# A change to a kernel

A Trainium2 kernel in raw Bass. Each change is traced through the code before it is run; then its result is given, and at the end why.

## The inputs

From the reference program:

~~~python
D_MODEL = 1024
BATCH = 1
SEQ = 512
DEPTH = 1
DEC_BATCH = 8
DEC_SEQ = 8
PAST_LEN = 2048
PAGE_SIZE = 128
N_HEADS = 8
HEAD_DIM = 64
N_KV_HEADS = 2
Q_PER_KV = N_HEADS // N_KV_HEADS
ATTN_WIDTH = N_HEADS * HEAD_DIM
CMP_BLOCK = 64
TOP_K_BLOCKS = 16
WINDOW = 512
WIN_QBLK = 128
SLC_QBLK = 32
FORCE_SCORE = 1.0e4
POOL_WIDTH = D_MODEL - ATTN_WIDTH
POOL_WINDOWS = (2, 4, 8, 16)
N_POOL_GROUPS = len(POOL_WINDOWS)
POOL_GROUP_WIDTH = POOL_WIDTH // N_POOL_GROUPS
POOL_BUF = max(POOL_WINDOWS) - 1
KV_COLS = 2 * N_KV_HEADS * HEAD_DIM
GATE_COLS = 3 * N_HEADS
IN_COLS = ATTN_WIDTH + 3 * KV_COLS + GATE_COLS + POOL_WIDTH
N_EXPERT_GROUPS = 4
EXPERTS_PER_GROUP = 4
N_EXPERTS = N_EXPERT_GROUPS * EXPERTS_PER_GROUP
D_EXPERT = 512
TOP_K_EXPERTS = 2
EPS = 1e-6
NEG = -1e30
kernel_name = 'hymba_nsa_pool_hmoe_step'
~~~

The reference program's inputs, by name, type and shape:

~~~text
x_prompt: float32 [1, 512, 1024]
x_sample: float32 [8, 8, 1024]
cache_cmp_kv: float32 [160, 128, 2, 2, 64]
cache_slc_kv: float32 [160, 128, 2, 2, 64]
state_win_kv: float32 [8, 512, 2, 2, 64]
state_pool: float32 [8, 15, 512]
page_table: int32 [8, 16]
norm1_g: float32 [1024]
w_in: float32 [1024, 1816]
q_norm_g: float32 [64]
k_norm_cmp_g: float32 [64]
k_norm_slc_g: float32 [64]
k_norm_win_g: float32 [64]
cmp_pos_emb: float32 [64, 64]
w_cmp_k: float32 [64, 64, 64]
w_cmp_v: float32 [64, 64, 64]
pool_w: float32 [4, 128, 128]
pool_scale: float32 [512]
w_out: float32 [1024, 1024]
norm2_g: float32 [1024]
w_router_group: float32 [1024, 4]
w_router_expert: float32 [1024, 16]
w_gate: float32 [16, 1024, 512]
w_up: float32 [16, 1024, 512]
w_down: float32 [16, 512, 1024]
~~~

## The kernel

This version passes the check below. Parts that the changes do not touch are left out, as marked.

~~~python
from contextlib import ExitStack
import concourse.bass as bass
import numpy as np
from concourse import mybir
F32 = mybir.dt.float32
I32 = mybir.dt.int32
ACT = mybir.ActivationFunctionType
ALU = mybir.AluOpType
X = mybir.AxisListType.X
P = 128
D = 1024
KC = D // P
SEQ, DB, DS, PAST = 512, 8, 8, 2048
NS = DB * DS
NT = SEQ + NS
TILES = 5
ROWS = [P, P, P, P, NS]
H, HD, KVH, G = 8, 64, 2, 4
PAGES = PAST // P
NPAGES = DB * PAGES
HALF_PAGES = PAGES // 2
NBS = PAST // 64
NBP = SEQ // 64
# ... lines 24 to 28 left out
NE, NG, EPG, DE = 16, 4, 4, 512
# ... lines 30 to 32 left out
SEATS = 96
BERTH = P - SEATS
TRIO = SEATS // BERTH
NJ = NE // (TRIO + 1) * TRIO
FIRST = NE * SEATS
# ... lines 38 to 49 stand in the diff
SIDE = 67
SLOTS = 2 * SIDE
BESIDE = 2 * (SIDE - 1)
NBALL = NPAGES * 2 + NBP
# ... lines 54 to 60 left out
         ("row", P), ("tile", TILES), ("valid", TILES), ("own", H), ("quad", 1)]
def place(h):
    return h % G * KVH + h // G
def routed_at(step):
    return ROUTING.index(step) + 1
def spread(ap, axis, n):
    shape = list(ap.shape)
    shape[axis] = n
# ... lines 69 to 86 left out
def after(m, j):
    return product_order().index((m, j)) + 1
# ... lines 89 to 96 left out
def place_loads():
    idle = [(0, i, s) for i, s in enumerate((2, 3, 4, 5, 1, 0, 6, 7))]
    placed, uses = {}, [0] * 8
    for n, (e, m, done) in enumerate(matrix_loads()):
        idle.sort()
        after, _, slot = idle.pop(0)
# ... lines 103 to 125 left out
DVE_MEAN, DVE_INVERSE, DVE_KEYS, DVE_TURN, DVE_PROMPT, DVE_LOGITS, DVE_PROBS, DVE_SCORE = 1, 2, 4, 4, 5, 7, 9, 11
DVE_PC, DVE_PC_MAX, DVE_PC_SLOPE, DVE_PC_SUM, DVE_PC_SHARE, DVE_MASK, DVE_VALUES, DVE_OWN = 11, 13, 14, 16, 17, 18, 21, 24
ACT_ROOT, ACT_EXP, ACT_PC_EXP, ACT_VALUES, ACT_TURNED = 1, 8, 15, 25, 26
def psum_plan():
    plan, used, nxt = {}, [0] * 8, [0]
    def add(name, bank=None, pool=8):
        if bank is None:
            bank = nxt[0] % pool
# ... lines 134 to 217 left out
        for half in range(2):
# ... lines 219 to 239 left out
def hybrid_step(nc, a, out, scratch):
    with ExitStack() as ctx:
        def sb(name, shape, dt=F32):
            return ctx.enter_context(nc.sbuf_tensor(name, shape, dt))
        def sem(name):
            return ctx.enter_context(nc.semaphore(name))
        def sems(name, n):
            return [sem(f"{name}{i}") for i in range(n)]
        bank = [ctx.enter_context(nc.psum_tensor(f"bank{i}", [P, 512], F32)) for i in range(8)]
        EXPERT_BANKS = (bank[0], bank[1]), (bank[2], bank[3]), (bank[7], bank[3]), bank[4], (bank[5], bank[6])
# ... lines 250 to 267 left out
        def view(t, o, *shape):
            n = int(np.prod(shape))
            v = t[:, o:o + n]
            if len(shape) == 2:
                v = v.rearrange("p (a b) -> p a b", b=shape[1])
            if len(shape) == 3:
                v = v.rearrange("p (a b c) -> p a b c", b=shape[1], c=shape[2])
            return v
        arena = sb("arena", [P, 6 * 4096])
        proj = sb("proj", [P, TILES, COLS])
        xh = sb("xh", [P, TILES, D])
# ... lines 279 to 284 left out
        kTw = sb("kTw", [P, NT])
        KCT = sb("KCT", [P, NBALL])
        VC = sb("VC", [P, 2, P])
# ... lines 288 to 296 left out
        st = sb("st", [P, 96])
        posc = sb("posc", [P, 2])
        kpb = sb("kpb", [P, KVH * NBP])
        ident, ones, upper, gsum, eones = (mats[:, i, :] for i in range(5))
        table, at = {}, 0
# ... lines 302 to 309 left out
        pflat = proj[:, :, :].rearrange("p a b -> p (a b)")
# ... lines 311 to 334 left out
        def chunk_free(eng, r, d):
# ... lines 336 to 340 left out
            else:
                eng.wait_ge(chunk_used, n + 1)
# ... lines 343 to 381 left out
        n2 = [view(qflat, i * D, D) for i in range(2)]
# ... lines 383 to 392 left out
        pair16 = view(kTw, 96, 2, TILES * NE).rearrange("p k (i e) -> p k i e", e=NE)
        pos, ex = (view(kTw, 256 + i * 10, 2, TILES) for i in range(2))
# ... lines 395 to 402 stand in the diff
        r1 = [view(kTw, 480 + i * 5, TILES) for i in range(10)]
        gates1 = sb("gates1", [P, 2, TILES])
        gates2 = sb("gates2", [P, 2, TILES])
        inside = sb("inside", [P, 2, TILES])
        row_i = sb("row_i", [P, 2, 2, TILES], I32)
        slot_i = sb("slot_i", [P, 2, TILES], I32)
        tokid = sb("tokid", [P, TILES], I32)
        idx = sb("idx", [P, NE], I32)
        idx_of_quads = sb("idx_of_quads", [P, QUADS, NJ], I32)
        chosen = view(kTw, 0, TILES + 1, NE)
        blocks = lambda t, n: [t[:, i * P:(i + 1) * P] for i in range(n)]
        picks = blocks(shares[:, :, :].rearrange("p a b -> p (a b)"), 4) + blocks(second[:, :, :].rearrange("p a b -> p (a b)"), 4) \
            + blocks(qTs[:, :, :].rearrange("p a b -> p (a b)"), 2)
# ... lines 416 to 421 stand in the diff
        wslot.append(view(amT[:, :, :].rearrange("p a b -> p (a b)"), 0, 4096))
        wslot.append(view(queries_bias, 0, 4096))
        placed = place_loads()
        xg = [view(pflat, i * D, D) for i in range(2)]
        def chunk_of(row, k):
            return row.rearrange("p (q k) -> p k q", k=KC)[:, k, :]
        def normed(i):
            return n2[i % 2] if i < TILES - 1 else xg[0]
        xgT = [view(pflat, (2 + i) * D, KC, P) for i in range(TRIO)]
        sg = [view(pflat, 5 * D + i * DE, DE) for i in range(TRIO)]
        heT = [view(pflat, 5 * D + (TRIO + i) * DE, DE // P, P) for i in range(2)]
        ytok = [view(pflat, 5 * D + (TRIO + 2) * DE, D), view(queries, 0, D)]
        over_yb = [expert_area(3 * 4096 + k * D, D) for k in range(2)]
        over_idx = sb("over_idx", [P, 1], I32)
        passed = sb("passed", [1, 1], I32)
# ... lines 437 to 443 stand in the diff
        ld_half = sem("first_quarter_of_w_in_loaded")
        ld_c0 = sem("identity_loaded")
# ... lines 446 to 459 left out
        st_out = sem("outputs_stored")
        st_res = sem("results_stored")
# ... lines 462 to 508 left out
        ld_w = sems("expert_matrix_loaded", 8)
        product = sem("expert_product_done")
        down_half = sem("half_of_down_done")
# ... lines 512 to 525 stand in the diff
        o_w = sem("more_matrices_loaded")
        o_x = sem("more_transposed")
        o_xc = sem("more_copied")
# ... lines 529 to 536 left out
        o_yl = sem("more_rows_gathered")
# ... lines 538 to 540 left out
        scattered = sem("tokens_scattered")
        quads_ready = sem("lanes_of_quads_ready")
        blocks_turned = sem("blocks_of_gathered_turned")
# ... lines 544 to 551 stand in the diff
            return k if half == 0 else HALF_PAGES + (k + 1) % HALF_PAGES
        def second_page(half, k):
# ... lines 554 to 560 left out
        def key_buffer_free(eng, t, j):
            n = 10 * t + j - 8
            if n >= 0:
                t0, j0 = n // 10, n % 10
                for name in [("win_s", t0)] if j0 >= 8 else [("slc_s", t0, j0 // 4, half) for half in range(2)]:
                    filled(eng, name)
# ... lines 567 to 572 stand in the diff
            def load_x(i, signal):
                src = a["x_prompt"][0, i * P:(i + 1) * P, :] if i < 4 else a["x_sample"].rearrange("b q d -> (b q) d")
                sp.dma_start(xh[0:ROWS[i], i, :], src).then_inc(signal, 16)
                if i == 4 and signal is ld_x[4]:
                    sp.dma_start(xh[NS:P, i, :], src).then_inc(signal, 16)
            load_x(0, ld_x[0])
            sp.dma_start(ident, a["c_mats"][:, 0, :]).then_inc(ld_c0, 16)
# ... lines 580 to 640 left out
            def store(dst, src, signal=st_out):
                sp.dma_start(dst, src).then_inc(signal, 16)
# ... lines 643 to 692 left out
            for t in range(2, PAIRS):
                filled(sp, ("slc_k", t - 2, 1, 1, 1))
                load_slc(2 * t, 0, 1)
                if t == 2:
# ... lines 697 to 699 left out
                    sp.wait_ge(st_out, 16 * N_OUT)
# ... lines 701 to 720 left out
            def load_matrix(e, m, after):
                slot = placed[e, m][0]
                if m < 2:
                    dst = wslot[slot].rearrange("p (k f) -> p k f", k=KC)
                    src = (a["w_gate"], a["w_up"])[m][e].rearrange("(p k) f -> p k f", p=P)
                else:
                    dst = wslot[slot].rearrange("p (k f) -> p k f", k=DE // P)
                    src = a["w_down"][e].rearrange("(k p) f -> p k f", p=P)
                if after:
                    sp.wait_ge(product, after)
                sp.dma_start(dst, src).then_inc(ld_w[slot], 16)
# ... lines 732 to 739 left out
            with sp.If(crowded(sp)):
                sp.wait_ge(product, after(2, NJ - 1))
                sp.wait_ge(early_added, 1)
                with sp.Fori(0, NE) as e:
                    sp.wait_ge(o_p, e * MORE)
                    for j in range(3):
                        if j < 2:
                            dst = wslot[j].rearrange("p (k f) -> p k f", k=KC)
                            src = (a["w_gate"], a["w_up"])[j][bass.ds(e, 1), :, :].rearrange("a (p k) f -> p (a k) f", p=P)
                        else:
# ... lines 750 to 761 stand in the diff
            def xT(i):
                n = ROWS[i]
# ... lines 764 to 796 left out
            def compress(r, d):
# ... lines 798 to 805 left out
                for par in range(2):
                    rows = slice(64 * par, 64 * par + 64)
# ... lines 808 to 862 left out
            def beside(u):
# ... lines 864 to 867 left out
                if u == PE_LOGITS:
# ... lines 869 to 871 left out
                    for t in range(PAIRS):
                        for s in range(2):
                            b = 2 * t + s
                            for h in range(KVH):
                                rows, q = slice(64 * h, 64 * h + 64), rows_of(s, h)
# ... lines 877 to 923 left out
            def p_scores(u):
# ... lines 925 to 927 left out
                for k in range(KVH):
                    rows = slice(64 * k, 64 * k + 64)
# ... lines 930 to 977 left out
            def scores_of(t, name, keys_at, n):
                opened(pe, name)
                for s in range(2):
                    for h in range(KVH):
                        rows, q = slice(64 * h, 64 * h + 64), rows_of(s, h)
# ... lines 983 to 1185 left out
                last = pe.matmul(ps("idx")[:, 0:NJ], picks[n], tok_at[:, k, i, :], start=n == 0, stop=n == 2 * TILES - 1)
            written(last, "idx")
            more = crowded(pe)
# ... lines 1189 to 1197 left out
            BG, BU, BX, BH, BY = EXPERT_BANKS
# ... lines 1199 to 1211 left out
            def both(j, m, dst, rows, c, start, stop):
                own, shared = (wslot[placed[e, m][0]][:, c] for e in experts_of(j))
                for q in range(TRIO + 1):
                    part = slice(BERTH * q, BERTH * (q + 1))
                    ins = pe.matmul(dst[part, :], rows[:, part], own if q < TRIO else shared, start=start, stop=stop)
                return ins
            def gate_product(j, between):
                pe.wait_ge(xgt_ready, 2 * j + 1 if j < BY_PE else BY_PE + j + 1)
                loaded(j, 0)
                if j >= 2:
                    pe.wait_ge(sg_ready, j - 1)
# ... lines 1223 to 1228 left out
                ins.then_inc(product, 1)
            def up_product(j, between):
# ... lines 1231 to 1233 left out
                for k in range(KC):
                    if k == KC // 2:
                        between()
                    ins = both(j, 1, BU[j % 2][:, :], xgT[j % TRIO][:, k, :], slice(k * DE, (k + 1) * DE), k == 0, k == KC - 1)
                ins.then_inc(product, 1)
            def hidden_T(j):
                pe.wait_ge(he_ready, j + 1)
# ... lines 1241 to 1247 stand in the diff
            def down_product(j, between):
                loaded(j, 2)
                pe.wait_ge(ht_taken, j + 1)
                for half in range(2):
# ... lines 1252 to 1255 left out
                    for k in range(DE // P):
                        c = k * D + half * 512
                        ins = both(j, 2, BY[half][:, :], heT[j % 2][:, k, :], slice(c, c + 512), k == 0, k == DE // P - 1)
# ... lines 1259 to 1265 stand in the diff
            for n, (m, j) in enumerate(order):
# ... lines 1267 to 1272 stand in the diff
                    hidden_T(NJ - 1)
                (gate_product, up_product, down_product)[m](j, between)
            with pe.If(more):
                pe.wait_ge(y_taken, 2 * NJ)
                with pe.Fori(0, NE) as e:
                    with pe.Fori(0, MORE) as t:
# ... lines 1279 to 1291 left out
                        for k in range(DE // P):
                            ins = pe.transpose(BH[:, k * P:(k + 1) * P], sg[0][:, k * P:(k + 1) * P], ident)
                        ins.then_inc(o_ht, 1)
                        pe.wait_ge(o_hc, n + 1)
                        for half in range(2):
                            for k in range(DE // P):
                                c = k * D + half * 512
# ... lines 1299 to 1313 stand in the diff
                filled(sc, name)
                return sc.activation(dst, ps(name)[:, :].rearrange("p (k t) -> p k t", k=4)[:, :, 0:n], ACT.Copy)
            sc.dma_start(g1[:, :], a["norm1_g"].rearrange("(k p) -> p k", p=P), allow_slow_non_contiguous=True).then_inc(ld_g1, 16)
            sc.wait_ge(cleared, 2)
            for i in range(TILES):
# ... lines 1319 to 1321 left out
                sc.activation(view(pflat, 0, D), xh[:, i, :], ACT.Square, accum_out=st[:, i:i + 1]).then_inc(act_sq, 1)
            sc.wait_ge(ms_ready, 1)
            sc.activation(st[:, 16:21], st[:, 8:13], ACT.Sqrt).then_inc(rt_ready, 1)
            sc.wait_ge(ms_ready, 2)
            for c in range(4):
                for i in range(TILES):
                    n = ROWS[i]
                    if (c * TILES + i) % 2 == 0:
                        filled(sc, ("in", c, i))
                        for q in range(2 if i == 4 else 0):
                            r = slice(NS * q, NS * q + NS)
                            last = sc.activation(proj[0:NS, 4, c * WC + q * WH:c * WC + (q + 1) * WH], ps(("in", c, 4))[r, 0:WH], ACT.Copy,
                                                 scale=rstd[r, 0, 4:5])
                        if i < 4:
                            last = sc.activation(proj[0:n, i, c * WC:(c + 1) * WC], ps(("in", c, i))[0:n, 0:WC], ACT.Copy,
                                                 scale=rstd[0:n, 0, i:i + 1])
                        read(last, ("in", c, i))
                if c == 2:
# ... lines 1340 to 1347 left out
                    sc.activation(gate[:, :, :], proj[:, :, CGATE:CGATE + 24], ACT.Exp, scale=-1.0).then_inc(g_exp, 1)
# ... lines 1349 to 1355 left out
            for i in range(TILES):
                n = ROWS[i]
                dst = qT[:, :, i * P:(i + 1) * P] if i < 4 else qTs[:, :, :]
                read(copy4(("qT", i), dst, n), ("qT", i))
            pairs = prompt_pairs()
            def p_exp(u):
# ... lines 1362 to 1364 left out
                for k in range(KVH):
# ... lines 1366 to 1368 left out
                    sc.activation(z, z, ACT.Exp, bias=st[:, m:m + 1], scale=-1.0, accum_out=st[:, d:d + 1]).then_inc(p_e, 1)
            for u in range(AHEAD):
                p_exp(u)
            for u in range(NP + 3):
# ... lines 1373 to 1383 left out
                if w is not None:
# ... lines 1385 to 1388 left out
                    sc.activation(shares[:, :, :], spread(d.rearrange("p (h a) -> p h a", a=1), 2, HD), ACT.Copy).then_inc(p_g, 1)
                w = fourth_at(u, 5)
                if w is not None:
# ... lines 1392 to 1396 left out
                    dst = amT[:, 0:4, i * P:(i + 1) * P] if b == 0 else second[:, :, :]
# ... lines 1398 to 1414 left out
                for r, d in compress_steps(u + 1):
                    if r == 1 and d % 4 == 3:
                        sc.wait_ge(regrouped, regrouped_at(0, HD - 1) + 1)
                        chunk_free(sc, r, d)
                        sc.activation(chunk_out(r, d), chunk_in(d), ACT.Copy).then_inc(by_scalar, 1)
            def exponentials(t):
                d = 72 + 2 * (t % 2)
                sc.wait_ge(s_z, t + 1)
                sc.activation(S[t % 2], S[t % 2], ACT.Exp, bias=st[:, 80:81], scale=-1.0, accum_out=st[:, d:d + 1]).then_inc(s_e, 1)
                sc.wait_ge(w_z, t + 1)
                sc.activation(SN[t % 2], SN[t % 2], ACT.Exp, bias=st[:, 81:82], scale=-1.0, accum_out=st[:, d + 1:d + 2]).then_inc(w_e, 1)
# ... lines 1426 to 1461 left out
            for i in range(TILES):
                n = ROWS[i]
                if i == 4:
# ... lines 1465 to 1467 left out
                    sc.sem_inc(h_moved, 1)
# ... lines 1469 to 1471 left out
                sc.activation(proj[0:n, 0:2, CU:CU + 512], xh[0:n, i, :].rearrange("p (k c) -> p k c", k=2), ACT.Square,
                              accum_out=st[0:n, 8 + i:9 + i]).then_inc(h_sq, 1)
                sc.wait_ge(h_ms, i + 1)
                sc.activation(st[0:n, 16 + i:17 + i], st[0:n, 24 + i:25 + i], ACT.Sqrt).then_inc(h_rt, 1)
# ... lines 1476 to 1481 left out
                sc.dma_start(scratch["n2"][i * P:i * P + n, :], normed(i)[0:n, :]).then_inc(n_stored[i % 2], 16)
            sc.wait_ge(routed, routed_at("exponents"))
# ... lines 1484 to 1486 left out
            def gate_taken(j):
                if j >= TRIO:
                    sc.wait_ge(ht_full, j - TRIO + 1)
                sc.wait_ge(product, after(0, j))
                sc.activation(sg[j % TRIO], BG[j % 2][:, :], ACT.Silu).then_inc(sg_ready, 1)
            def down_taken(j):
                if j >= 2:
                    sc.wait_ge(st_y[j % 2], j // 2 * 32)
                for half in range(2):
                    sc.wait_ge((down_half, product)[half], (j + 1, after(2, j))[half])
                    sc.activation(ytok[j % 2][:, half * 512:(half + 1) * 512], BY[half][:, :], ACT.Copy).then_inc(y_taken, 1)
                    if j + 1 < NJ:
                        c = slice(half * 512, (half + 1) * 512)
                        sc.wait_ge(y_taken, j * 2 + half + 1)
                        sc.dma_start(scratch["y"].rearrange("(r j) d -> r j d", j=NJ - 1)[0:P, j, c], ytok[j % 2][:, c])\
# ... lines 1502 to 1507 stand in the diff
                    down_taken(j)
            with sc.If(more):
                with sc.Fori(0, NE) as e:
                    with sc.Fori(0, MORE) as t:
# ... lines 1512 to 1520 left out
                        for half in range(2):
                            sc.activation(more_rows[:, half * 512:(half + 1) * 512], BY[half][:, :], ACT.Copy).then_inc(o_y, 1)
                        sc.wait_ge(o_y, n * 2 + 2)
                        dst = scratch["more_y"].rearrange("(r e) d -> r e d", e=NE)[bass.ds(t * P, P), bass.ds(e, 1), :]
                        sc.dma_start(dst, more_rows.rearrange("p (a d) -> p a d", a=1)).then_inc(o_st, 16)
        @block.vector
        def _(ve):
            steps = [0]
            def link(ins):
                steps[0] += 1
                ins.then_inc(dve, 1)
                ve.wait_ge(dve, steps[0])
# ... lines 1533 to 1545 left out
            ve.tensor_scalar(st[:, 8:13], st[:, 0:5], 1.0 / D, EPS, ALU.mult, ALU.add).then_inc(ms_ready, 1)
            ve.wait_ge(rt_ready, 1)
            ve.reciprocal(rstd[:, 0, :], st[:, 16:21]).then_inc(ms_ready, 1)
# ... lines 1549 to 1594 left out
            def raw(r):
                for par in range(2):
# ... lines 1597 to 1599 left out
                    for g in range(2):
                        rows = slice(64 * g, 64 * g + 64)
# ... lines 1602 to 1612 left out
            ve.wait_ge(dve, steps[0])
# ... lines 1614 to 1618 left out
            def turned(src, dst, prompt_at, signal, halves=range(2)):
                s4 = src.rearrange("p (g n h) -> p g n h", g=2, h=2)
                pages_at = dst[:, 0:DB * NBS].rearrange("p (g n r) -> p g n r", g=2, r=2)
                for h in halves:
                    for par in range(2):
                        at, of = slice(64 * h, 64 * h + 64), slice(64 * par, 64 * par + 64)
                        ve.tensor_copy(pages_at[at, :, :, par], s4[of, :, 0:NPAGES // 2, h]).then_inc(signal, 1)
                        blocks = s4[of, :, NPAGES // 2:SIDE - 1, h].rearrange("p (a g) n -> p a g n", a=1)
                        to = prompt_at.rearrange("p (a g n r) -> p a g n r", g=2, n=2, r=2)[at, :, :, :, par]
                        ve.tensor_copy(to, spread(blocks, 1, to.shape[1])).then_inc(signal, 1)
            def queries_of_sample(part):
                taken(ve, ("qT", 4))
                for h, half in share([(h, half) for h in range(KVH) for half in range(2)], AHEAD, part):
                    dst = queries[64 * half:64 * half + 64, 0:PAIRS * P].rearrange("p (b k g q) -> p k g b q", k=KVH, g=G, q=DS)[:, h]
# ... lines 1633 to 1637 left out
            def beside(u):
# ... lines 1639 to 1643 left out
                if DVE_INVERSE <= u < DVE_INVERSE + 2:
                    ve.wait_ge(kc_rt, 1)
                    part = slice((u - DVE_INVERSE) * BESIDE, (u - DVE_INVERSE + 1) * BESIDE)
# ... lines 1647 to 1709 left out
                if u == DVE_OWN:
                    filled(ve, "vcT")
                    rows = slice(0, H * NBP)
# ... lines 1713 to 1912 left out
            for i in range(TILES):
# ... lines 1914 to 1920 left out
                def inverse_root():
                    ve.wait_ge(h_sq, i + 1)
                    ve.tensor_scalar(st[0:n, 24 + i:25 + i], st[0:n, 8 + i:9 + i], 1.0 / D, EPS, ALU.mult, ALU.add).then_inc(h_ms, 1)
                    ve.wait_ge(h_rt, i + 1)
                    ve.reciprocal(rstd[0:n, 1, i:i + 1], st[0:n, 16 + i:17 + i]).then_inc(n_ready, 1)
# ... lines 1926 to 1981 left out
            for i in range(TILES):
                for k in range(2):
                    ve.tensor_scalar(picks[2 * i + k], table["row"], row[:, k, i:i + 1], None, ALU.is_equal).then_inc(picks_ready, 1)
# ... lines 1985 to 1987 left out
            ve.sem_inc(routed, 1)
            filled(ve, "idx")
            ve.tensor_copy(idx[:, 0:NJ], ps("idx")[:, 0:NJ]).then_inc(routed, 1)
            ve.tensor_copy(last_token, ps("idx")[:, NJ - 1:NJ])
            read(ve.tensor_copy(seats, ps("idx")[:, 0:NJ]), "idx")
# ... lines 1993 to 1996 left out
            ve.tensor_tensor(r1[6], top[:, 1, :], top[:, 0, :], ALU.subtract).then_inc(routed, 1)
# ... lines 1998 to 2001 left out
            ve.sem_inc(routed, 1)
# ... lines 2003 to 2011 left out
            ve.sem_inc(routed, 1)
            BG, BU, BX, BH, BY = EXPERT_BANKS
# ... lines 2014 to 2018 left out
            def turned_rows(j):
                ve.wait_ge(xg_ld[j % 2], 16 + (j // 2) * QUADS * 16)
                if j >= TRIO:
                    ve.wait_ge(product, after(1, j - TRIO))
                x = xgT[j % TRIO]
                for q in range(QUADS):
                    ve.transpose(x[:, :, q * LANES:(q + 1) * LANES], xg[j % 2][:, q * QD:(q + 1) * QD].rearrange("p (i k) -> p k i", k=KC))\
                        .then_inc(blocks_turned, 1)
# ... lines 2027 to 2033 stand in the diff
                ve.wait_ge(ht_full, j + 1)
# ... lines 2035 to 2052 stand in the diff
            link(ve.scalar_tensor_tensor(slot_f, pos, float(NE), which, ALU.mult, ALU.add))
            link(ve.tensor_copy(slot_i[:, :, :], slot_f))
# ... lines 2055 to 2072 stand in the diff
            for n, (m, j) in enumerate(order):
                if n + 1 < len(order) and order[n + 1][0] == 2:
                    if m == 1 and order[n + 1][1] == j:
                        gathered_rows(0)
                        hidden(j)
                        hidden_taken(j)
                        continue
# ... lines 2080 to 2091 stand in the diff
                        ve.wait_ge(o_x, n + 1)
                        ve.tensor_tensor(xgT[0][:, 4:8, :], BX[1][:, :].rearrange("p (k t) -> p k t", k=4), bc(g2_rows[:, 4:8], P), ALU.mult)\
                            .then_inc(o_xc, 1)
# ... lines 2095 to 2098 left out
                        ve.tensor_copy(heT[0], BH[:, :].rearrange("p (k t) -> p k t", k=4)).then_inc(o_hc, 1)
                for i in range(TILES):
                    m = ROWS[i]
                    ve.wait_ge(o_yl, 32 * (i + 1))
                    for k in range(2):
# ... lines 2104 to 2114 stand in the diff
            def alone(ins, signal):
                n = counts[id(signal)] = counts.get(id(signal), 0) + 1
                ins.then_inc(signal, 1)
                po.wait_ge(signal, n)
            alone(po.memset(st[:, :], 0.0), cleared)
# ... lines 2120 to 2141 left out
            def store_windows(b):
                po.wait_ge(ld_win_state[b % 4], 16 * (b // 4 + 1))
                dst = out["new_win_kv_sample"][b].rearrange("q c h d -> q (c h d)")
                po.dma_start(dst[0:120, :], wst[b % 4][8:P, 0, :]).then_inc(st_win[b % 4], 16)
                po.dma_start(dst[120:504, :].rearrange("(n p) c -> p n c", p=P), wst[b % 4][:, 1:4, :]).then_inc(st_win[b % 4], 16)
# ... lines 2147 to 2208 left out
            po.wait_ge(routed, routed_at("indices"))
            po.wait_ge(n_stored[0], 48)
            po.wait_ge(n_stored[1], 32)
            for j in range(BY_PE):
                po.indirect_dma_start(xg[j % 2], None, scratch["n2"], bass.IndirectOffsetOnAxis(idx[:, j:j + 1], 0))\
# ... lines 2214 to 2219 stand in the diff
                    po.wait_ge(blocks_turned, QUADS * (j - 2 * BY_PE + 1))
# ... lines 2221 to 2227 stand in the diff
            po.wait_ge(blocks_turned, QUADS * (NJ - BY_PE))
            for i in range(TILES):
                n = ROWS[i]
# ... lines 2231 to 2237 stand in the diff
                    n = ROWS[i]
                    for k in range(2):
                        po.indirect_dma_start(scratch["tokens"], bass.IndirectOffsetOnAxis(slot_i[0:n, k, i:i + 1], 0),
                                              tokid[0:n, i:i + 1], None).then_inc(scattered, 16)
                po.wait_ge(scattered, 16 * 2 * TILES)
                with po.Fori(0, NE) as e:
                    with po.Fori(0, MORE) as t:
# ... lines 2245 to 2251 left out
                        po.wait_ge(early_added, 1)
# ... lines 2253 to 2256 left out
                for i in range(TILES):
                    m = ROWS[i]
                    if i:
                        po.wait_ge(o_add, 2 * i)
# ... lines 2261 to 2266 stand in the diff
            po.wait_ge(st_pool, 16 * (1 + DB))
N_C1 = 16 * (1 + 3 + 2 + 4 + 2 + 1 + 2)
N_OUT = 3 + 3 + DB
def tables():
# ... lines 2271 to 2320 left out
    for g, w in enumerate(WINDOWS):
# ... lines 2322 to 2329 left out
        row = np.arange(120)
# ... lines 2331 to 2353 left out
def kernel(**inputs):
# ... lines 2355 to 2358 left out
    for name, value in [(n, inputs[n]) for n in _INS] + list(tables().items()):
        value = np.ascontiguousarray(value)
        arrays[f"in_{name}"] = value
        ins[name] = nc.dram_tensor(f"in_{name}", value.shape, mybir.dt.from_np(value.dtype), kind="ExternalInput").ap()
    for name, shape in _OUTS:
        outs[name] = nc.dram_tensor(f"out_{name}", shape, F32, kind="ExternalOutput").ap()
# ... lines 2365 to 2370 stand in the diff
    return tuple(r.results[0][f"out_{name}"] for name, _ in _OUTS)
~~~

## The check

Each version is built for the chip and then run in the instruction-level simulator with its race detector on. The run must end, and the outputs must be finite and agree with the reference within bounds. A version can fail by a data race, a semaphore race, a deadlock, NaN or inf, wrong values, a read of memory that it has not written, or a refusal by the build. The simulator fills memory that was never written with NaN and refuses most reads of bytes that still belong to an earlier tile. The race detector takes semaphore waits and drains, with what follows from them, as order. Queue order serves between TensorE's matmuls and transposes, except in the row-tile case below; on another engine it does not order a compute instruction's write after an earlier compute instruction's read, whatever the distance. It also counts as data races, when nothing orders them, two engines on one PSUM bank and 32-partition quadrant, reads included; two matmuls from different row tiles of one tiling mode into one bank and quadrant; and two Pool instructions in which different Q7 cores both read or both write the same 16 partitions, the cores being counted from each operand's start partition. A wait on an engine's compute instruction covers its earlier compute instructions. Most reads of SBUF or PSUM bytes last written under another tensor's name are refused, padding included.

## Change 1, to the kernel above

~~~diff
--- before.py
+++ after.py
@@ -38,12 +38,13 @@
 EARLY = (NJ - 1) * P
 QUADS, LANES = 4, P // 4
 QD = D // QUADS
-ROUTING = ("counts", "indices", "exponents", "quads", "last_shares", "places")
+ROUTING = ("counts", "indices", "exponents", "quads", "last_shares", "places", "seat_indices")
 BY_PE = 2
 EPS = 1e-6
 NEG = -1e30
-WARM = (1, 1, 3, 3, 3)
-FINAL = (0, 1, 2, 3, 4, 7, 5)
+WARM = (1, 1, 3, 3, 2)
+FINAL = (0, 1, 2, 3)
+UNUSED = 1024
 AHEAD = 3
 TINY = 1.1754943508222875e-38
 PAIRS = 4
@@ -395,8 +396,11 @@
         slot_f = view(kTw, 276, 2, TILES)
         last_hot = view(kTw, 300, 2, TILES)
         is_last = view(kTw, 310, 2, TILES)
-        last_token, last_share = view(kTw, 320, 1), view(kTw, 321, 1)
-        last_at = view(kTw, 322, TILES)
+        last_columns = view(kTw, 300, 2, 2 * TILES)
+        last_token, last_share, last_used = view(kTw, 320, 1), view(kTw, 321, 1), view(kTw, 322, 1)
+        last_at, last_shift = view(kTw, 323, 1), view(kTw, 324, 1)
+        not_last = view(kTw, 544, 2, TILES)
+        by_token = view(kTw, 554, TILES, 4)
         over_f = view(kTw, 286, 2, TILES)
         in_fourth, base, late, job, row, beyond, which = (view(kTw, 330 + i * 10, 2, TILES) for i in range(7))
         r4 = [view(kTw, 400 + i * 20, TILES, NG) for i in range(4)]
@@ -416,6 +420,8 @@
         lanes_of, seats = view(queries, 512, QUADS, P), view(kTw, 532, NJ)
         tok_at = view(pflat, 8960, 2, TILES * NJ).rearrange("p k (i e) -> p k i e", e=NJ)
         nmax = sb("nmax", [1, 1], I32)
+        seat_table = sb("seat_table", [P, 4])
+        seat_idx = sb("seat_idx", [P, 2], I32)
         def expert_area(o, *shape):
             return view(arena, (SLC + o) % (6 * 4096), *shape)
         wslot = [expert_area(i * 4096, 4096) for i in range(6)]
@@ -437,7 +443,8 @@
         at_last = [placed[e, m][0] for e in experts_of(NJ - 1) for m in range(3)]
         spare = [wslot[s] for s in range(8) if s not in at_last]
         yb = [[view(spare[i // 2], (i % 2 * 2 + k) * D, D) for k in range(2)] for i in range(4)] + [xg]
-        spot = blocks(pflat[:, 8704:8960], 2) + blocks(KCT[:, 0:2 * P], 2) + blocks(VC[:, 0, :], 1)
+        same_token, token_diagonal, spot_of_sample = pflat[:, 8704:8704 + P], pflat[:, 8704 + P:8960], VC[:, 0, 0:NS]
+        seat_rows, other_rows = (view(pflat, (2 + i) * D, D) for i in range(2))
         more_rows = expert_area(5 * 4096, D)
         ld_x = sems("x_loaded", TILES)
         ld_win = sems("w_in_loaded", 2)
@@ -512,14 +519,14 @@
         xg_ld = sems("tokens_gathered", 2)
         xt_full = sem("gathered_transposed")
         xgt_ready = sem("gathered_copied")
-        sg_ready = sem("silu_ready")
+        sg_ready = sem("silu_and_scaled_seat_rows_ready")
         he_ready = sem("hidden_ready")
         ht_full = sem("hidden_transposed")
         ht_taken = sem("hidden_copied")
         y_taken = sem("expert_rows_copied")
         st_y = sems("expert_rows_stored", 2)
         y_ld = sems("expert_rows_gathered", TILES)
-        y_ready = sem("result_halves_ready")
+        y_ready = sem("result_rows_ready")
         o_idx = sem("more_idx_loaded")
         o_passed = sem("more_idx_passed")
         o_xg = sem("more_tokens_gathered")
@@ -544,8 +551,9 @@
         picks_ready = sem("slot_onehots_ready")
         early_added = sem("gathered_rows_added")
         last_full = sem("last_shares_and_products_full")
+        ld_seat = sem("seat_tables_and_rows_moved")
         routed = sem("routing_step_done")
-        last_ready = sem("last_spread_ready")
+        last_ready = sem("last_seat_matrices_ready")
         def rows_of(s, h):
             return slice(64 * s + 32 * h, 64 * s + 32 * h + 32)
         def first_page(half, k):
@@ -567,6 +575,8 @@
         def crowded(eng):
             eng.wait_ge(routed, routed_at("counts"))
             return eng.value_load(nmax[:, :], min_val=0, max_val=NT) > SEATS
+        def uncrowded(eng):
+            return eng.value_load(nmax[:, :], min_val=0, max_val=NT) < SEATS + 1
         block = ctx.enter_context(nc.Block())
         @block.sync
         def _(sp):
@@ -750,12 +760,13 @@
                             dst = wslot[j].rearrange("p (k f) -> p k f", k=DE // P)
                             src = a["w_down"][bass.ds(e, 1), :, :].rearrange("a (k p) f -> p (a k) f", p=P)
                         sp.dma_start(dst, src).then_inc(o_w, 16)
-            for n in range(2 * TILES):
-                i, c = n % TILES, slice(n // TILES * 512, (n // TILES + 1) * 512)
-                sp.wait_ge(y_ready, n + 1)
-                dst = out["y_prompt"][0, i * P:(i + 1) * P, c] if i < 4 else out["y_sample"].rearrange("b q d -> (b q) d")[:, c]
-                sp.dma_start(dst, xh[0:ROWS[i], i, c]).then_inc(st_res, 16)
-            sp.wait_ge(st_res, 32 * TILES)
+            for i in range(TILES - 1):
+                sp.wait_ge(y_ready, i + 1)
+                sp.dma_start(out["y_prompt"][0, i * P:(i + 1) * P, :], xh[:, i, :]).then_inc(st_res, 16)
+            sp.wait_ge(y_ready, TILES + 3)
+            sp.dma_start(out["y_sample"].rearrange("b q d -> (b q) d"), xh[0:NS, TILES - 1, :]).then_inc(st_out, 16)
+            sp.wait_ge(st_res, 16 * (TILES - 1))
+            sp.wait_ge(st_out, 16 * (N_OUT + 1))
         @block.tensor
         def _(pe):
             pe.wait_ge(ld_c0, 16)
@@ -1241,7 +1252,7 @@
                 if j:
                     pe.wait_ge(ht_taken, j)
                 else:
-                    pe.wait_ge(last_ready, 1)
+                    pe.wait_ge(last_ready, 3)
                 for k in range(DE // P):
                     ins = pe.transpose(BH[:, k * P:(k + 1) * P], sg[j % TRIO][:, k * P:(k + 1) * P], ident)
                 ins.then_inc(ht_full, 1)
@@ -1259,7 +1270,8 @@
                     ins.then_inc((down_half, product)[half], 1)
             pe.wait_ge(routed, routed_at("last_shares"))
             for n in range(2 * TILES):
-                last = pe.matmul(BH[:, 0:1], picks[n], last_hot[:, n % 2, n // 2:n // 2 + 1], start=n == 0, stop=n == 2 * TILES - 1)
+                c = n % 2 * TILES + n // 2
+                last = pe.matmul(BH[:, 0:2], picks[n], last_columns[:, :, c], start=n == 0, stop=n == 2 * TILES - 1)
             last.then_inc(last_full, 1)
             gathered_T(0)
             order = product_order()
@@ -1267,6 +1279,9 @@
                 def between():
                     if (m, j) == (0, 0):
                         gathered_T(1)
+                    if n == 2:
+                        pe.wait_ge(last_ready, 2)
+                        pe.matmul(BH[:, P:2 * P], ones, token_diagonal, start=True, stop=True).then_inc(last_full, 1)
                     if n + 1 < len(order) and order[n + 1][0] == 2 and order[n + 1][1] < NJ - 1:
                         hidden_T(order[n + 1][1])
                 if (m, j) == (2, NJ - 1):
@@ -1299,15 +1314,11 @@
                                 ins = pe.matmul(BY[half][:, :], heT[0][:, k, :], wslot[2][:, c:c + 512], start=k == 0, stop=k == DE // P - 1)
                         ins.then_inc(o_p, 1)
                 pe.wait_ge(o_y, 2 * NE * MORE)
-            pe.wait_ge(last_ready, TILES)
-            for n in range(2 * TILES):
-                i, half = n % TILES, n // TILES
-                if i == 0:
+            for n, (stationary, rows) in enumerate(((same_token, P), (spot_of_sample, NS))):
+                for half in range(2):
                     pe.wait_ge(y_taken, 2 * NJ - 1 + half)
-                if n >= 7:
-                    pe.wait_ge(y_ready, n - 6)
-                pe.matmul(bank[FINAL[n % 7]][0:ROWS[i], :], spot[i][:, 0:ROWS[i]], ytok[(NJ - 1) % 2][:, half * 512:(half + 1) * 512],
-                          start=True, stop=True).then_inc(last_full, 1)
+                    pe.matmul(bank[FINAL[2 * n + half]][0:rows, :], stationary, ytok[(NJ - 1) % 2][:, half * 512:(half + 1) * 512],
+                              start=True, stop=True).then_inc(last_full, 1)
         @block.scalar
         def _(sc):
             def copy4(name, dst, n):
@@ -1502,6 +1513,9 @@
                             .then_inc(st_y[j % 2], 16)
             more = crowded(sc)
             for m, j in product_order():
+                if (m, j) == (0, NJ - 1):
+                    sc.wait_ge(ld_seat, 48)
+                    sc.activation(seat_rows, seat_rows, ACT.Copy, scale=seat_table[:, 2:3]).then_inc(sg_ready, 1)
                 if m == 0:
                     gate_taken(j)
                 if m == 2:
@@ -2027,7 +2041,7 @@
                 ve.wait_ge(blocks_turned, QUADS * (j - BY_PE + 1))
                 ve.tensor_tensor(x, x, bc(g2_rows[:, :], P), ALU.mult).then_inc(xgt_ready, 1)
             def hidden(j):
-                ve.wait_ge(sg_ready, j + 1)
+                ve.wait_ge(sg_ready, j + 1 + (j == NJ - 1))
                 ve.wait_ge(product, after(1, j))
                 ve.tensor_tensor(sg[j % TRIO], sg[j % TRIO], BU[j % 2][:, :], ALU.mult).then_inc(he_ready, 1)
             def hidden_taken(j):
@@ -2035,18 +2049,33 @@
                 if j >= 2:
                     ve.wait_ge(product, after(2, j - 2))
                 ve.tensor_copy(heT[j % 2], BH[:, :].rearrange("p (k t) -> p k t", k=DE // P)).then_inc(ht_taken, 1)
-            def last_spread():
+            def last_seats():
                 ve.wait_ge(last_full, 1)
-                link(ve.tensor_copy(last_share, BH[:, 0:1]))
-                for i in range(TILES):
-                    ve.tensor_scalar(spot[i], table["row"], last_at[:, i:i + 1], last_share, ALU.is_equal, ALU.mult)\
-                        .then_inc(last_ready, 1)
+                ve.tensor_copy(last_share, BH[:, 0:1])
+                link(ve.tensor_copy(last_used, BH[:, 1:2]))
+                link(ve.scalar_tensor_tensor(last_shift, last_token, -float(UNUSED), last_used, ALU.add, ALU.mult))
+                link(ve.tensor_scalar(seat_idx[:, 0:1], last_shift, float(UNUSED), None, ALU.add))
+                ve.tensor_scalar(spot_of_sample, table["row"][:, 0:NS], last_at, last_share, ALU.is_equal, ALU.mult).then_inc(last_ready, 1)
+                ve.tensor_scalar(token_diagonal, ident, last_token, None, ALU.mult).then_inc(last_ready, 1)
+            def seats_of_same_token():
+                ve.wait_ge(last_full, 2)
+                ve.tensor_scalar(same_token, BH[:, P:2 * P], last_token, last_share, ALU.is_equal, ALU.mult).then_inc(last_ready, 1)
+            def seat_indices():
+                ve.wait_ge(ld_seat, 32)
+                ve.tensor_copy(seat_idx[:, 1:2], seat_table[:, 0:1]).then_inc(routed, 1)
             def gathered_rows(i):
                 n = ROWS[i]
                 ve.wait_ge(y_ld[i], 32)
                 for k in range(2):
                     link(ve.scalar_tensor_tensor(xh[0:n, i, :], yb[i][k][0:n, :], gates1[0:n, k, i:i + 1], xh[0:n, i, :],
                                                  ALU.mult, ALU.add))
+            def other_row_added():
+                ve.wait_ge(ld_seat, 64)
+                link(ve.scalar_tensor_tensor(seat_rows, other_rows, seat_table[:, 1:2], seat_rows, ALU.mult, ALU.add))
+            def last_half_added(x, n, half):
+                part = x[:, half * 512:(half + 1) * 512]
+                ve.wait_ge(last_full, 3 + 2 * n + half)
+                ve.tensor_tensor(part, bank[FINAL[2 * n + half]][0:part.shape[0], :], part, ALU.add).then_inc(y_ready, 1)
             gathered(0)
             link(ve.tensor_tensor(pair16, hot, over_k(wide("expert", NE)), ALU.mult))
             link(ve.tensor_reduce(which, pair16, X, ALU.add))
@@ -2055,18 +2084,26 @@
             link(ve.scalar_tensor_tensor(over_f, row, NJ - 1.0, job, ALU.mult, ALU.add))
             link(ve.tensor_tensor(over_f, over_f, is_last, ALU.subtract))
             link(ve.tensor_scalar(row_i[:, 0], over_f, EARLY - 1.0, None, ALU.min))
+            link(ve.tensor_scalar(not_last, is_last, -1.0, 1.0, ALU.mult, ALU.add))
+            other = by_token[:, :, 0]
+            link(ve.tensor_tensor(other, over_f[:, 0], over_f[:, 1], ALU.subtract))
+            link(ve.tensor_tensor(other, other, not_last[:, 0], ALU.mult))
+            link(ve.tensor_tensor(other, other, over_f[:, 1], ALU.add))
+            link(ve.tensor_scalar(other, other, EARLY - 1.0, None, ALU.min))
+            ve.tensor_copy(by_token[:, :, 2], st[:, 16:16 + TILES])
+            ve.memset(by_token[:, :, 3], 0.0)
             link(ve.tensor_scalar(over_f, slot_f, -float(FIRST), None, ALU.add))
             link(ve.tensor_scalar(row_i[:, 1], over_f, 0.0, None, ALU.max))
             link(ve.tensor_scalar(inside[:, :, :], over_f, 0.0, None, ALU.is_lt))
-            ve.sem_inc(routed, 1)
             link(ve.tensor_tensor(gates1[:, :, :], gates2[:, :, :], inside[:, :, :], ALU.mult))
             link(ve.tensor_tensor(gates2[:, :, :], gates2[:, :, :], gates1[:, :, :], ALU.subtract))
-            link(ve.tensor_scalar(is_last, is_last, -1.0, 1.0, ALU.mult, ALU.add))
-            link(ve.tensor_tensor(gates1[:, :, :], gates1[:, :, :], is_last, ALU.mult))
-            link(ve.tensor_scalar(last_at, table["tile"], -1.0, last_token, ALU.mult, ALU.add))
-            last_spread()
+            link(ve.tensor_tensor(gates1[:, :, :], gates1[:, :, :], not_last, ALU.mult))
+            link(ve.tensor_tensor(by_token[:, :, 1], gates1[:, 0, :], gates1[:, 1, :], ALU.add))
+            ve.sem_inc(routed, 1)
+            link(ve.tensor_scalar(last_at, table["tile"][:, TILES - 1:TILES], -1.0, last_token, ALU.mult, ALU.add))
+            last_seats()
             gathered(1)
-            more = crowded(ve)
+            more, calm = crowded(ve), uncrowded(ve)
             ve.wait_ge(xgt_ready, 2 * BY_PE)
             turned_rows(BY_PE)
             order = product_order()
@@ -2080,12 +2117,22 @@
                     hidden_taken(order[n + 1][1])
                 if m == 1:
                     hidden(j)
+                if n == 2:
+                    seats_of_same_token()
                 if m == 2 and j + TRIO < NJ:
                     turned_rows(j + TRIO)
-            for i in range(1, TILES):
-                gathered_rows(i)
-            ve.sem_inc(early_added, 1)
+                if (m, j) == (2, NJ - 2 * TRIO):
+                    seat_indices()
+            with ve.If(calm):
+                ve.sem_inc(y_ready, 1)
+                for i in range(1, TILES - 1):
+                    gathered_rows(i)
+                    ve.sem_inc(y_ready, 1)
+                other_row_added()
             with ve.If(more):
+                for i in range(1, TILES):
+                    gathered_rows(i)
+                ve.sem_inc(early_added, 1)
                 with ve.Fori(0, NE) as e:
                     with ve.Fori(0, MORE) as t:
                         n = e * MORE + t
@@ -2104,11 +2151,14 @@
                         ve.scalar_tensor_tensor(xh[0:m, i, :], over_yb[k][0:m, :], gates2[0:m, k, i:i + 1], xh[0:m, i, :],
                                                 ALU.mult, ALU.add).then_inc(o_add, 1)
                         ve.wait_ge(o_add, 2 * i + k + 1)
-            for n in range(2 * TILES):
-                i, half = n % TILES, n // TILES
-                x = xh[0:ROWS[i], i, half * 512:(half + 1) * 512]
-                ve.wait_ge(last_full, n + 2)
-                ve.tensor_tensor(x, bank[FINAL[n % 7]][0:ROWS[i], :], x, ALU.add).then_inc(y_ready, 1)
+                ve.sem_inc(y_ready, TILES - 1)
+                ve.wait_ge(o_yl, 32 * TILES + 16)
+            for half in range(2):
+                last_half_added(seat_rows, 0, half)
+            with ve.If(calm):
+                gathered_rows(TILES - 1)
+            for half in range(2):
+                last_half_added(xh[0:NS, TILES - 1, :], 1, half)
         @block.gpsimd
         def _(po):
             counts = {}
@@ -2214,6 +2264,13 @@
                     .then_inc(xg_ld[j % 2], 16)
             po.wait_ge(routed, routed_at("quads"))
             for j in range(BY_PE, NJ):
+                if j == NJ // 2:
+                    po.wait_ge(routed, routed_at("places"))
+                    po.dma_start(scratch["by_token"].rearrange("(i p) c -> p i c", p=P), by_token).then_inc(ld_seat, 16)
+                if j == NJ // 2 + 1:
+                    po.wait_ge(ld_seat, 16)
+                    po.indirect_dma_start(seat_table[:, :], None, scratch["by_token"], bass.IndirectOffsetOnAxis(idx[:, NJ - 1:NJ], 0))\
+                        .then_inc(ld_seat, 16)
                 if j < 2 * BY_PE:
                     po.wait_ge(xt_full, 2 * (j - BY_PE) + 2)
                 else:
@@ -2221,7 +2278,11 @@
                 for q in range(QUADS):
                     po.indirect_dma_start(xg[j % 2][:, q * QD:(q + 1) * QD], None, scratch["n2"].rearrange("n (a c) -> (n a) c", a=QUADS),
                                           bass.IndirectOffsetOnAxis(idx_of_quads[:, q, j:j + 1], 0)).then_inc(xg_ld[j % 2], 16)
-            po.wait_ge(routed, routed_at("places"))
+            po.wait_ge(product, after(1, NJ - 2))
+            po.wait_ge(ld_seat, 32)
+            po.indirect_dma_start(seat_rows, None, scratch["n2"], bass.IndirectOffsetOnAxis(idx[:, NJ - 1:NJ], 0)).then_inc(ld_seat, 16)
+            po.wait_ge(routed, routed_at("seat_indices"))
+            po.wait_ge(ld_seat, 48)
             po.wait_ge(st_y[0], 32 * (NJ // 2))
             po.wait_ge(st_y[1], 32 * (NJ // 2 - 1))
             po.wait_ge(product, after(2, NJ - 2))
@@ -2231,7 +2292,10 @@
                 for k in range(2):
                     po.indirect_dma_start(yb[i][k][0:n, :], None, scratch["y"], bass.IndirectOffsetOnAxis(row_i[0:n, 0, k, i:i + 1], 0))\
                         .then_inc(y_ld[i], 16)
-            with po.If(crowded(po)):
+                if i == TILES - 2:
+                    po.indirect_dma_start(other_rows, None, scratch["y"], bass.IndirectOffsetOnAxis(seat_idx[:, 1:2], 0)).then_inc(ld_seat, 16)
+            more = crowded(po)
+            with po.If(more):
                 po.wait_ge(ld_zero, 16 * 5)
                 po.wait_ge(ld_c1, N_C1)
                 for i in range(TILES):
@@ -2261,6 +2325,16 @@
                     for k in range(2):
                         po.indirect_dma_start(over_yb[k][0:m, :], None, scratch["more_y"],
                                               bass.IndirectOffsetOnAxis(row_i[0:m, 1, k, i:i + 1], 0)).then_inc(o_yl, 16)
+            po.wait_ge(st_res, 16 * (TILES - 1))
+            y_rows = out["y_prompt"].rearrange("b s d -> (b s) d")
+            with po.If(more):
+                po.wait_ge(ld_seat, 64)
+                po.indirect_dma_start(seat_rows, None, y_rows, bass.IndirectOffsetOnAxis(seat_idx[:, 0:1], 0),
+                                      bounds_check=SEQ - 1, oob_is_err=False).then_inc(o_yl, 16)
+            po.wait_ge(y_ready, TILES + 1)
+            po.indirect_dma_start(y_rows, bass.IndirectOffsetOnAxis(seat_idx[:, 0:1], 0), seat_rows, None,
+                                  bounds_check=SEQ - 1, oob_is_err=False).then_inc(ld_seat, 16)
+            po.wait_ge(ld_seat, 80)
             for s in st_win:
                 po.wait_ge(s, 64)
             po.wait_ge(st_out, 16 * N_OUT)
@@ -2365,6 +2439,7 @@
     scratch = {"n2": nc.dram_tensor("normed_rows", (NT, D), F32).ap(),
                "tokens": nc.dram_tensor("token_of_slot", (NE * CAP, 1), I32).ap(),
                "y": nc.dram_tensor("expert_rows", (EARLY, D), F32).ap(),
+               "by_token": nc.dram_tensor("seat_table_by_token", (TILES * P, 4), F32).ap(),
                "more_y": nc.dram_tensor("more_expert_rows", (NE * MORE * P, D), F32).ap()}
     hybrid_step(nc, ins, outs, scratch)
     r = run_bass_kernel_spmd(nc, [arrays], core_ids=[0])
~~~

### Trace

1. Hunks in order.
 - Constants: ROUTING gains a 7th step, WARM's last entry becomes 2, FINAL becomes banks 0 to 3, UNUSED = 1024.
 - Views in kTw (columns 300 to 324 and 544 to 574); `seat_table` [P,4] and `seat_idx` [P,2].
 - `spot` is replaced by `same_token`, `token_diagonal`, `spot_of_sample`; `seat_rows` and `other_rows` lie in proj.
 - New semaphore `ld_seat`; `uncrowded`.
 - SP: four whole-tile stores, then y_sample on `st_out`.
 - PE: two-column pick matmul, a `ones` matmul at n == 2, `last_ready` 3, four final matmuls.
 - ACT: seat rows scaled before gate 11.
 - DVE: by_token, last_seats, same-token matrix, calm/more branches, final adds.
 - Pool: by_token store, three gathers, one scatter, one reload for crowded runs. DRAM scratch `by_token` [640,4].

2. Sizes. TRIO = 96/32 = 3, NJ = 12, EARLY = 1408. Do the kTw views collide? `last_columns` at 300..320 is exactly last_hot plus is_last. Scalars sit at 320 to 324, `in_fourth` starts at 330, r1 ends at 530, `seats` is 532..544, `not_last` 544..554, `by_token` 554..574, and kTw has 576 columns. In pflat, ytok[0] ends at 5120+2560+1024 = 8704; the two matrices fill 8704..8960, and tok_at begins there. No overlap is visible. The new SBUF tensors hold 24 bytes per partition.

3. Routing counts. The printed DVE increments run counts 1, indices 2, exponents 3, quads 4, last_shares 5, places 6, seat_indices 7. Places moved after `by_token[:, :, 1]`, and every by_token column precedes a linked instruction, so its wait covers the unlinked copy and memset. The Pool wait for places sits at j == 6, ahead of the by_token store and of the final gathers. DVE reaches places after gathered(0), whose rows Pool gathers ahead of that wait, so there is no loop.

4. PE pick matmul: moving operand `last_columns[:, :, c]` with c = k*5+i gives share and use count per seat in BH[:,0:2]. Formerly `is_last` was inverted in place while PE could read it; now `not_last` is separate, which removes that hazard. The lines first computing is_last are left out.

5. last_seats. The copies to last_share and last_used are covered by the link. (token−1024)*used+1024 gives the token, or 1024 for an empty seat. spot_of_sample raises last_ready to 1, token_diagonal to 2. PE at n == 2 waits for 2, then overwrites BH[:,128:256], so the DVE read of BH[:,0:2] is over. That matmul raises last_full to 2; DVE reads BH and raises last_ready to 3; hidden_T(0) waits for 3 before reusing bank 4.

6. Can that loop deadlock? It would if order[3] were (2,0): hidden_T(0) would wait for seats_of_same_token while DVE sat in hidden_taken(0) first. `product_order` is left out. The DVE loop calls hidden_taken of the next down product and then hidden(j) when m == 1, which fits (1,j) followed by the down product of an earlier job, so the first down likely comes later than n = 3. No printed line establishes the cycle.

7. Seat rows share bytes with xgT[0] and other_rows with xgT[1]. Last readers are up 9 and up 10. Pool waits `product, after(1, NJ - 2)`, covering both; xgT[2] serves job 11. All are views of proj, so the tensor name is unchanged.

8. ld_seat: by_token store 16, awaited; table gather 32, awaited; seat_rows 48, awaited; other_rows 64; scatter 80. Each follows a wait on the previous value. ACT waits for 48 before scaling, which covers seat_table too. DVE's seat_indices wait for 32 comes after turned_rows(9) at (2,6), whose gather is behind the table gather on Pool.

9. ACT at gate 11 now waits on Pool, which waits on up 10. PE's up 10 needs earlier SiLUs and hidden rows, not ACT's gate-11 work. sg_ready is 11 after gate 10, 12 after scaling, 13 after gate 11; hidden(11) waits 11+1+1 = 13. PE's gate waits of j−1 ≤ 10 are unaffected. That same wait for 13 orders the ACT write of seat_rows before DVE's `other_row_added`.

10. Values. n2 is gathered and multiplied by g2 later, so n2 times root st[:,16+i] restores the residual. Column 0 picks over_f[1] if choice 0 is last, otherwise over_f[0], clamped to 1407; column 1 is the remaining gate. same_token[s,s'] = share[s] where tokens agree, so the matmul sums both seats of one token. When both choices are last, the other gate is 0 and both seats hold equal rows, so a repeated scatter index delivers the same data whichever write lands. Trainium skill's DMA page says one writer's data is kept on such repeats. Empty seats have index 1024 and sample tokens 512..575; both exceed bound 511 and are dropped. Padding rows of tile 4 in by_token are written and not selected.

11. Final matmuls go to banks 0 to 3. Earlier readers included ACT gates, DVE hidden and, on bank 3, DVE gathered; outside the crowded branch y_taken 23 follows all ACT reads of these banks, and xgt_ready, he_ready and ht_taken precede down 11. Each output has its own bank, so a DVE read of one does not meet the next PE write, as the PSUM page of the Trainium skill requires.

12. Stores. Calm branch: tile 0 was added in the loop, sem_inc gives 1, tiles 1 to 3 give 4; seat halves 5 and 6; sample halves 7 and 8. SP waits 1..4, then 8. Pool waits st_res 64 and y_ready 6, then scatters: the prompt stores have landed first. In the crowded branch sem_inc of 4 precedes DVE's wait for o_yl 176 = 160+16, and Pool's reload needs st_res 64, which follows that sem_inc. No cycle. early_added is awaited only by crowded branches.

13. st_out: could the new increment satisfy a wait for 224? SP had a wait for 16*N_OUT before it, so all 14 earlier stores have completed; the last SP wait asks for 240. WARM's use is left out.

14. Operands: ACT and DVE scalars are [P,1] fp32 in SBUF, DVE ops have one PSUM input, Pool touches no PSUM, and the int32 seat indices are written by conversion as row_i was. The riskiest access is the seat_rows gather over xgT[0], closed by `po.wait_ge(product, after(1, NJ - 2))`; next is the BH exchange at n == 2, closed by last_ready 2 and 3. The forecast is a pass, with the unseen product order and bounds-check handling as the remaining doubt.

Verdict before the run: it passes the check (chance of passing: 77 in 100).

### Result

The version deadlocked.

~~~text
DeadlockException: Deadlock detected!
simulate(): machine quiescent with 6 timeline(s) still parked — deadlock:
  Core 0: DVE waits for an instruction of its own.
  The program has branches, so an instruction said to be still to come may never run.
  Core 0: DVE is stuck at I-8619 (TensorScalarPtr, kernel.py:2070): dve_step (Sem155) is 139 and must be >= 147. DVE I-8619 (TensorScalarPtr, kernel.py:2070) would add 1, but DVE is stuck at it.
  Core 0: ACT is stuck at I-11050 (EventSemaphore): barrier_Pool_Activation_PE_DVE_SP_release (Sem97) is 0 and must be >= 1. PL I-11059 (EventSemaphore) would add 4, but comes 1 instruction after I-11058, where PL is stuck.
  Core 0: SP is stuck at I-2106 (DMACopy, kernel.py:767): result_rows_ready (Sem227) is 6 and must be >= 8. DVE I-8624 (TensorTensor, kernel.py:2078) would add 1, but comes 2 instructions after I-8619, where DVE is stuck; 1 more instruction would add to it.
  Core 0: PE is stuck at I-11052 (EventSemaphore, just after kernel.py:1320): barrier_Pool_Activation_PE_DVE_SP_release (Sem97) is 0 and must be >= 1. PL I-11059 (EventSemaphore) would add 4, but comes 1 instruction after I-11058, where PL is stuck.
  Core 0: PL is stuck at I-11058 (EventSemaphore): barrier_Pool_Activation_PE_DVE_SP_gather (Sem96) is 2 and must be >= 4. SP I-11055 (Drain, just after kernel.py:767) would add 1, but comes 3 instructions after I-2106, where SP is stuck; 1 more instruction would add to it.
~~~

## Trying a fix

`link` counts `steps[0]` while the kernel is built, so both exclusive branches raise it, but only one branch runs. With B links before them, calm has 7: six in `gathered_rows(1)` to `(3)` and one in `other_row_added`. The `more` branch has 8, in `gathered_rows(1)` to `(4)`. The next link, in the second calm branch, waits for B+16 = 147, but only B+8 = 139 arrived; I-8619 carries that wait. SP then lacks `y_ready` 8. Change 1 set this off by putting `gathered_rows` in branches. Crowded runs would stall too: their first link waits for B+8 at B+1. Both paths must start at B and end at one total. Rewinding Python's count before `more`, plus one increment in calm, gives B+8 on both.

~~~diff
--- before.py
+++ after.py
@@ -2124,4 +2124,5 @@
                 if (m, j) == (2, NJ - 2 * TRIO):
                     seat_indices()
+            steps_before = steps[0]
             with ve.If(calm):
                 ve.sem_inc(y_ready, 1)
@@ -2130,4 +2131,6 @@
                     ve.sem_inc(y_ready, 1)
                 other_row_added()
+                ve.sem_inc(dve, 1)
+            steps[0] = steps_before
             with ve.If(more):
                 for i in range(1, TILES):
~~~

Both branches now leave `dve` at B+8, and the two links of `gathered_rows(TILES - 1)` wait for B+9 and B+10. The added increment follows the wait for B+7, so no earlier wait can count it wrongly. No printed link follows the second calm branch. The remaining risk is a fault the deadlock hid: the final sample adds and stores, the row scatter, or the crowded path, which may run here for the first time. A pass is more likely than not. Chance of passing: 80 in 100.

The patched version passed the check.

The run confirms that calm links reach their targets. It does not show that the crowded path ran, and the patched version was not run on a chip. The patch cures the fault and keeps the whole change. "Both paths must start at B and end at one total" overstates it: the only printed links after the branches stand in the second `with ve.If(calm):`, so resuming at B+7 without the added increment would also do.

## Why change 1 failed

The rule is in the kernel's own code: `steps[0] += 1` runs in Python for every `link` that is built, while `dve` rises only for instructions that run. Before the change the `gathered_rows` loop stood outside the branches, so every link built there also ran.

A chip would hang too (not run): no later increment can reach the wait. The Trainium skill's page on debugging hangs lists unsatisfiable semaphore waits as a cause.

The trace in hindsight. Step 12 went wrong. It walked the calm branch for `y_ready` and `st_res` alone, and said of the crowded path "No cycle", which was false as well (not run). The semaphore `dve`, hidden in `link`, was never counted. Step 3 also leaned on `link` ("a linked instruction, so its wait covers"), rightly there, since its links stand ahead of the branches; step 12 did not ask whether the targets stay reachable inside and past them.

The printed `def link(ins)` with `steps[0] += 1`, together with `link(` inside `gathered_rows` and `other_row_added`, showed the mismatch. The printed instructions inside `ve.If(more)` in the kernel before used counts such as `o_add`.

Steps 5, 9 and 11 recount correctly, and the patched version passed. Step 6's doubt about product order was not the cause. Step 4 was false about the kernel before: its printed pick matmul read `last_hot` and not `is_last`, so the in-place inversion was no hazard shown there; it is the new matmul that reads `is_last`, through `last_columns`. The trace named no second fault, and the passing run showed none.

To carry over. When a helper keeps its semaphore target in a build-time counter, and a change moves its calls under runtime branches, add up the increments on each path and compare them with the target of every wait inside and after the branches.
